# A change to a kernel

A Trainium2 kernel in Tile. Each change is traced through the code before it is run; then its result is given, and at the end why.

## The inputs

From the reference program:

~~~python
D_MODEL = 1024
BATCH = 1
SEQ = 512
DEPTH = 1
D_MIX = 2 * D_MODEL
D_ML = D_MIX // 2
N_ML_HEADS = 4
ML_HEAD_DIM = D_ML // N_ML_HEADS
QK_CONV = 4
ML_CHUNK = 128
D_CV = D_MIX - D_ML
CV_KERNEL = 31
N_IN = 2 * D_ML + D_ML + D_ML + 2 * N_ML_HEADS + 2 * D_CV
D_FF = ((8 * D_MODEL // 3 + 127) // 128) * 128
FFN_KERNEL = 3
N_MOD = 6
EPS = 1e-6
kernel_name = "hymba_style_mlstm_conformer_convffn_block"
_drawn_inputs = setup_inputs
def setup_inputs(seed: int = 0) -> dict:
    key = jax.random.key(seed)
    ks = jax.random.split(key, 24)
    def nrm(k, shape, scale):
        return jax.random.normal(k, shape, jnp.float32) * scale
    def gain(k, shape):
        return 1.0 + nrm(k, shape, 0.05)
    Ly = DEPTH
    fbias = jnp.linspace(3.0, 6.0, N_ML_HEADS, dtype=jnp.float32)[None, :] + nrm(ks[9], (Ly, N_ML_HEADS), 0.1)
    return {
        "x": nrm(ks[0], (BATCH, SEQ, D_MODEL), 1.0),
        "c": nrm(ks[1], (BATCH, D_MODEL), 1.0),
        "ada_w": nrm(ks[2], (Ly, D_MODEL, N_MOD * D_MODEL), 0.5 * D_MODEL ** -0.5),
        "ada_b": nrm(ks[3], (Ly, N_MOD * D_MODEL), 0.02),
        "mix_pre_g": gain(ks[4], (Ly, D_MODEL)),
        "mix_post_g": gain(ks[5], (Ly, D_MODEL)),
        "w_in": nrm(ks[6], (Ly, D_MODEL, N_IN), D_MODEL ** -0.5),
        "qk_conv_w": nrm(ks[7], (Ly, QK_CONV, 2 * D_ML), QK_CONV ** -0.5),
        "qk_conv_b": nrm(ks[8], (Ly, 2 * D_ML), 0.02),
        "igate_b": nrm(ks[10], (Ly, N_ML_HEADS), 0.1),
        "fgate_b": fbias,
        "ml_norm_g": gain(ks[11], (Ly, D_ML)),
        "cv_dw_w": nrm(ks[12], (Ly, CV_KERNEL, D_CV), CV_KERNEL ** -0.5),
        "cv_dw_b": nrm(ks[13], (Ly, D_CV), 0.02),
        "cv_ln_g": gain(ks[14], (Ly, D_CV)),
        "cv_ln_b": nrm(ks[15], (Ly, D_CV), 0.02),
        "w_out": nrm(ks[16], (Ly, D_MIX, D_MODEL), D_MIX ** -0.5),
        "ffn_pre_g": gain(ks[17], (Ly, D_MODEL)),
        "ffn_post_g": gain(ks[18], (Ly, D_MODEL)),
        "ffn_up": nrm(ks[19], (Ly, D_MODEL, 2 * D_FF), D_MODEL ** -0.5),
        "ffn_conv_w": nrm(ks[20], (Ly, FFN_KERNEL, 2 * D_FF), FFN_KERNEL ** -0.5),
        "ffn_conv_b": nrm(ks[21], (Ly, 2 * D_FF), 0.02),
        "ffn_down": nrm(ks[22], (Ly, D_FF, D_MODEL), D_FF ** -0.5),
    }
def setup_inputs(seed=0):
    import zlib
    import numpy as np
    out = dict(_drawn_inputs(seed))
    spreads = {}
    factors = {'mix_pre_g': 3.764,
     'mix_post_g': 3.507,
     'qk_conv_b': 64.0,
     'igate_b': 200.0,
     'ml_norm_g': 5.96,
     'cv_dw_b': 6.54,
     'cv_ln_g': 4.35,
     'cv_ln_b': 22.314,
     'ffn_pre_g': 3.004,
     'ffn_post_g': 3.99,
     'ffn_conv_b': 7.391}
    for name, (base, spread) in spreads.items():
        noise = np.random.default_rng([zlib.crc32(name.encode()), seed]).standard_normal(out[name].shape)
        drawn = base * np.exp(spread * noise) if base else spread * noise
        out[name] = __import__('jax').numpy.asarray(drawn.astype(out[name].dtype))
    for name, factor in factors.items():
        out[name] = (out[name] * factor).astype(out[name].dtype)
    return out
~~~

## The kernel

This version passes the check below. Parts that the changes do not touch are left out, as marked.

~~~python
from contextlib import ExitStack, contextmanager
import numpy as np
import concourse.bass as bass
import concourse.tile as tile
from concourse import mybir
from concourse._compat import with_exitstack
from concourse.masks import make_identity
F32 = mybir.dt.float32
F32R = mybir.dt.float32r
BF16 = mybir.dt.bfloat16
AF = mybir.ActivationFunctionType
ALU = mybir.AluOpType
PSUM = bass.MemoryType.PSUM
P = 128
D = 1024
T = 512
KT = D // P
NT = T // P
H = 4
DH = 256
DFF = 2816
NF = DFF // P
# ... lines 23 to 30 left out
RAWS = 2
VEC = {}
# ... lines 33 to 43 left out
def decoder_layer(ctx, tc, w_glu0, x, xT, c, adaT, vecs, w_glu, w_qko, w_v0, w_v, w_out, w_up, w_down, out):
    nc = tc.nc
    V, S, G, PE = nc.vector, nc.scalar, nc.gpsimd, nc.tensor
    const = ctx.enter_context(tc.tile_pool(name="const", bufs=1))
    slots = ctx.enter_context(tc.tile_pool(name="slots", bufs=SLOTS))
    wpool = ctx.enter_context(tc.tile_pool(name="wpool", bufs=WSLOTS))
    raws = ctx.enter_context(tc.tile_pool(name="raws", bufs=RAWS))
    upool = ctx.enter_context(tc.tile_pool(name="upool", bufs=1))
    dram = ctx.enter_context(tc.tile_pool(name="dram", bufs=1, space=bass.MemoryType.DRAM))
    adas = ctx.enter_context(tc.tile_pool(name="adas", bufs=ADAS))
    vpool = ctx.enter_context(tc.tile_pool(name="vpool", bufs=2))
    cvs = ctx.enter_context(tc.tile_pool(name="cvs", bufs=CVS))
    small = ctx.enter_context(tc.tile_pool(name="small", bufs=6))
    psum = ctx.enter_context(tc.tile_pool(name="psum", bufs=1, space=PSUM))
    @contextmanager
    def in_order():
# ... lines 60 to 64 left out
        for ins in traced[a:]:
            if ins.engine in (V.engine, S.engine, G.engine):
# ... lines 67 to 70 left out
    def slot(name, dt=F32):
        return slots.tile([P, T], dt, tag="t", name=name)
    def mmbank(name):
        return psum.tile([P, T], F32, tag="mm", bufs=4, name=name)
    def atbank(name):
        return psum.tile([P, T], F32, tag="at", bufs=2, name=name)
# ... lines 77 to 79 left out
    def cvbank(name):
        return cvpool[0].tile([P, T], F32, tag="cv", name=name)
    ident = const.tile([P, P], F32, name="ident")
    make_identity(nc, ident)
    ones = const.tile([P, P], F32, name="ones")
    V.memset(ones, 1.0)
    tri = const.tile([P, P], F32, name="tri")
    G.affine_select(out=tri, in_=ones, pattern=[[1, P]], compare_op=ALU.is_ge, fill=0.0, base=0, channel_multiplier=-1)
    cmask = const.tile([P, P], F32, name="cmask")
    V.memset(cmask, 0.0)
    G.affine_select(out=cmask, in_=cmask, pattern=[[1, P]], compare_op=ALU.is_ge, fill=1e30, base=0, channel_multiplier=-1)
    zero = const.tile([P, 1], F32, name="zero")
    V.memset(zero, 0.0)
    mhalf = const.tile([P, NT], F32, name="mhalf")
    V.memset(mhalf, -0.5)
    vec = const.tile([P, NVEC], F32, name="vec")
    cb = const.tile([P, D], F32, name="cb")
# ... lines 97 to 99 left out
    xn = [[slot(f"xn{tt}_{hf}") for hf in range(2)] for tt in range(NT)]
# ... lines 101 to 112 left out
    first_silu = const.tile([P, 1], F32, name="first_silu")
    S.activation(first_silu, zero, AF.Silu)
    mod = const.tile([P, 48], F32, name="mod")
# ... lines 116 to 128 left out
    def w_split(src, name, pool=None, tag="w", eng=None):
# ... lines 130 to 134 left out
        (eng or G).tensor_tensor(out=lo[:, :n], in0=src, in1=hi[:, :n].bitcast(F32), op=ALU.subtract)
        return hi, lo
    def w_load(view, name, pool=None, tag="w"):
        n = view.shape[1]
        r = raws.tile([P, 2048], F32, tag="raw", name=name)
# ... lines 140 to 145 left out
    def mm3(ps, a, b, start, stop):
        PE.matmul(ps, a[0], b[0], start=start, stop=False)
        PE.matmul(ps, a[0], b[1], start=False, stop=False)
        PE.matmul(ps, a[1], b[0], start=False, stop=stop)
    def colsum(acc, n, name):
        ps = atbank(name)
# ... lines 152 to 154 left out
    def bcast(col, n, name, bank=atbank):
        ps = bank(name)
# ... lines 157 to 159 left out
    def rms_bcast(ps, n, scale, name, bank=atbank):
# ... lines 161 to 164 left out
        G.tensor_tensor(out=r[:, :m], in0=t[:, :m], in1=mhalf[:, :m], op=ALU.pow)
# ... lines 166 to 170 left out
    def first_load(k):
        r = raws.tile([P, 2048], F32, tag="raw", name=f"ada{k}")
        for i in range(2):
            nc.sync.dma_start(r[:, i * D : (i + 1) * D], adaT[k][:, i * D : (i + 1) * D])
        first.append(r)
# ... lines 176 to 179 left out
    xjunks = [slot(f"xjunk{hf}") for hf in range(2)]
    TURNED = KT // 2
    def x_turn(tt, xs):
        dg = slot(f"dg{tt}")[:, :P]
# ... lines 184 to 187 left out
    xT_ps = [mmbank(f"xT{j}") for j in range(TURNED)]
    rb_ps = atbank("rb")
    last = None
    for tt in range(NT):
        if tt == 2:
            bp1 = const.tile([P, KT], F32, name="bp1")
            V.tensor_scalar(out=bp1, in0=vcols("ada_b", 0, 2 * KT).rearrange("p (j two) -> p j two", two=2)[:, :, 0], scalar1=1.0, scalar2=None,
                            op0=ALU.add)
            g32 = const.tile([P, KT], F32, name="g32")
# ... lines 197 to 200 left out
        if tt == 1:
            S.activation(cb, cps, AF.Silu)
            cspool.__exit__(None, None, None)
            cvpool.append(ctx.enter_context(tc.tile_pool(name="cvpool", bufs=2, space=PSUM)))
# ... lines 205 to 208 left out
        G.tensor_tensor(out=last[:, 1:], in0=last[:, :1], in1=mhalf[:, :1], op=ALU.pow)
    x_turn(NT - 1, last)
    rb = slot("rb_s")
    part = {}
    def ada_sum(k, i):
        if i == 0:
            part[k] = small.tile([P, 2], F32, tag="adap", name=f"adap{k}")
        junk = small.tile([P, D], BF16, tag="junk", bufs=1, name=f"junk{k}_{i}")
        V.scalar_tensor_tensor(out=junk, in0=first[k][:, i * D : (i + 1) * D], scalar=1.0, in1=cb, op0=ALU.mult, op1=ALU.mult,
                               accum_out=part[k][:, i : i + 1])
    for i in range(2):
        ada_sum(0, i)
    xr = [slot(f"xr{j}") for j in range(KT)]
# ... lines 222 to 226 left out
    def u_tiles(name):
        hi = upool.tile([P, KT, T], F32R, tag="uh", name=f"{name}h")
        lo = upool.tile([P, KT, T], F32R, tag="ul", name=f"{name}l")
        return hi, lo, [(hi[:, j, :], lo[:, j, :]) for j in range(KT)]
    _, _, u = u_tiles("u")
# ... lines 232 to 241 left out
    banks0 = [mmbank(f"glu{i}") if i < 4 else atbank(f"glu{i}") if i < 6 else cvbank(f"glu{i}") for i in range(G0)]
    def passes(wk, k, which):
        for a, b in ((0, 0), (1, 0), (0, 1)):
            for i in which:
                PE.matmul(banks0[i], blk(wk, i)[a], u[k][b], start=k == 0 and a == b, stop=False)
    for k in range(KT):
# ... lines 248 to 262 left out
        V.tensor_scalar(out=gs, in0=part[k][:, :1], scalar1=bp1[:, k : k + 1], scalar2=g32[:, k : k + 1], op0=ALU.add, op1=ALU.mult)
        V.tensor_scalar(out=sh, in0=part[k][:, 1:], scalar1=vcol("ada_b", 2 * k + 1), scalar2=None, op0=ALU.add)
# ... lines 265 to 300 left out
        else:
            for i, ps in enumerate(banks0):
                mm3(ps, blk(wk, i), u[k], False, k == KT - 1)
    opening.__exit__(None, None, None)
    for i, ps in enumerate(banks0):
# ... lines 306 to 310 left out
    def glu_gate(i):
        t = slot(f"gt{i}")
# ... lines 313 to 315 left out
    def proj(ps, pieces, off):
        for k in range(KT):
            mm3(ps, blk(pieces, off + k), u[k], k == 0, k == KT - 1)
    for i in range(G0 // 2):
        glu_gate(i)
    for i in range(G0 // 2, KT):
        glu_weights(i)
        for half in range(2):
            ps = mmbank(f"glu{i}_{half}")
# ... lines 325 to 327 left out
    cvw = const.tile([P, CK * KT], F32, name="cvw")
# ... lines 329 to 331 left out
    gz = const.tile([P, NT, 2 * H], F32, name="gz")
    GB = 2 * H
    def make_v(h):
        n = DH + (0 if h else GB)
        wv = []
        for q in range(0, KT, 4):
            r = raws.tile([P, 2048], F32, tag="raw", name=f"wv{h}_{q}")
# ... lines 339 to 343 left out
            else:
                wv += [tuple(w[:, :n] for w in w_split(r[:, i * n : (i + 1) * n], f"wv{h}_{q + i}")) for i in range(4)]
        dt = F32R if h in SPLIT else F32
        va = vpool.tile([P, 2 * T + 8], dt, tag="vh", name=f"v{h}").rearrange("p (c n) -> p c n", c=NT)
        V.tensor_copy(va[:, :, DH:], ones[:, None, :2].to_broadcast([P, NT, 2]))
        vs[h] = [va[:, cc, :] for cc in range(NT)]
        if h in SPLIT:
            vl = [slot(f"vl{h}_{i}", F32R) for i in range(2)]
            vl = [vl[cc // 2][:, (cc % 2) * DH : (cc % 2 + 1) * DH] for cc in range(NT)]
            vs[h] = [(va[:, cc, :], vl[cc]) for cc in range(NT)]
        banks = [mmbank(f"v{h}_{tt}") for tt in range(NT)]
        for tt, ps in enumerate(banks):
            ts = slice(tt * P, (tt + 1) * P)
            for k in range(KT):
                mm3(ps[:, :n], (u[k][0][:, ts], u[k][1][:, ts]), wv[k], k == 0, k == KT - 1)
            if h == 0:
                V.tensor_tensor(out=gz[:, tt, :], in0=ps[:, DH : DH + GB], in1=vcols("gate_b", 0, GB), op=ALU.add)
            S.activation(va[:, tt, :DH], ps[:, :DH], AF.Copy)
            if h in SPLIT:
                V.tensor_tensor(out=vl[tt], in0=ps[:, :DH], in1=va[:, tt, :DH].bitcast(F32), op=ALU.subtract)
            if tt > 1:
                yield
    def pair(z, hi, lo):
# ... lines 367 to 369 left out
    def conv4(ps, i, name):
        t = slot(f"{name}c")
        w = lambda tap: vcol("qk_conv_w", tap * 16 + i)
        S.activation(t, ps, AF.Identity, bias=vcol("qk_conv_b", i), scale=w(3))
# ... lines 374 to 377 left out
    ghalf = const.tile([P, KT], F32, name="ghalf")
# ... lines 379 to 383 left out
    def head_load(h):
        pieces = []
        for part in range(3):
            pieces += w_load(w_qko[3 * h + part], f"wqko{h}_{part}")
        heads[h] = (pieces, [], [], [])
    def head_proj(h, i):
        pieces, qs, ks, so = heads[h]
        ps = mmbank(f"qko{h}_{i}")
        proj(ps, pieces, i * KT)
        e = 2 * h + i % 2
        if i < 2:
            qs.append(conv4(ps, e, f"q{h}_{i}"))
        elif i < 4:
            ks.append(conv4(ps, 8 + e, f"k{h}_{i}"))
        else:
            t = slot(f"so{h}_{i}")
            S.activation(t, ps, AF.Tanh, scale=0.5)
            so.append(t)
# ... lines 402 to 404 left out
    def attention(h):
        _, qs, ks, so = heads[h]
# ... lines 407 to 409 left out
        for cc in range(NT):
            n = NS[cc]
            sp = atbank(f"s{h}_{cc}")
            for d in range(2):
                if two:
                    mm3(sp[:, :n], [z[:, cc * P : (cc + 1) * P] for z in ks[d]], [z[:, cc * P :] for z in qs[d]], d == 0, d == 1)
# ... lines 416 to 418 left out
            if two:
                E[h][cc] = pair(E[h][cc], *halves_e[cc])
# ... lines 421 to 424 left out
        hn = [slot(f"hn{h}_{i}") for i in range(2)]
        for tt in range(NT):
            o = atbank(f"o{h}_{tt}")
# ... lines 428 to 445 left out
        G.tensor_tensor(out=dm, in0=dm, in1=dm, op=ALU.mult)
        G.tensor_tensor(out=ssq, in0=ssq, in1=dm, op=ALU.add)
        G.tensor_tensor(out=fac, in0=ssq, in1=mhalf, op=ALU.pow)
# ... lines 449 to 452 left out
        for e in range(2):
            tp = atbank(f"hT{h}_{e}")
# ... lines 455 to 459 left out
            hi, lo = slot(f"hh{h}_{e}", F32R), slot(f"hl{h}_{e}", F32R)
# ... lines 461 to 464 left out
    for _ in make_v(0):
        pass
    def g16(name):
        return const.tile([P, NT, H], F32, name=name)
    fpre = gz[:, :, H : 2 * H]
    fa, fe, fu, fl, fr, lf = (g16(f"g_{i}") for i in ("fa", "fe", "fu", "fl", "fr", "lf"))
    S.activation(fa, fpre, AF.Abs)
    S.activation(fe, fa, AF.Exp, scale=-1.0)
    V.tensor_scalar(out=fu, in0=fe, scalar1=1.0, scalar2=None, op0=ALU.add)
    S.activation(fl, fu, AF.Ln)
    V.reciprocal(fr, fu)
    V.scalar_tensor_tensor(out=fa, in0=fu, scalar=-1.0, in1=fe, op0=ALU.add, op1=ALU.subtract)
    V.tensor_tensor(out=fr, in0=fr, in1=fa, op=ALU.mult)
    V.tensor_tensor(out=fl, in0=fl, in1=fr, op=ALU.subtract)
    V.scalar_tensor_tensor(out=lf, in0=fpre, scalar=0.0, in1=fl, op0=ALU.min, op1=ALU.subtract)
# ... lines 480 to 487 left out
    Ms = const.tile([P, T], F32R, name="Ms")
    V.memset(Ms.bitcast(F32), 0.0)
    rowsel = const.tile([P, H], F32R, name="rowsel")
    V.tensor_tensor(out=rowsel, in0=ident[:, :H], in1=ident[:, LOW : LOW + H], op=ALU.add)
    def make_E(h):
        mb = atbank(f"Mb{h}")
        PE.matmul(mb, rowsel[:, h : h + 1].to_broadcast([P, P]), Ms, start=True, stop=True)
        md = slot(f"Md{h}")
# ... lines 496 to 507 left out
    fps = atbank("fcum")
# ... lines 509 to 515 left out
    aps = atbank("aT")
    for tt in range(NT):
        PE.matmul(aps[:H, tt * P : (tt + 1) * P], ga[:, tt, :], ident, start=True, stop=True)
    Mr = slot("Mr")[:H, :]
# ... lines 520 to 523 left out
    mps = atbank("mtok")
# ... lines 525 to 534 left out
    gains = const.tile([P, 4 * KT], F32, name="gains")
    rows_d = [dram.tile([D], F32, tag=f"row{i}", name=f"row_d{i}") for i in range(4)]
    def send_rows(a, n, queue=nc.scalar):
        ps = mmbank(f"gT{a}") if a == KT else atbank(f"gT{a}")
        PE.transpose(ps[:n, :P], gains[:, a : a + n], ident)
        t = slot(f"gTs{a}")[:, :P]
# ... lines 541 to 543 left out
    def row(i, make, name, queue=nc.scalar):
        rows = make(name) if make is not cvtile else [make(f"{name}r{hf}") for hf in range(2)]
        for hf, r in enumerate(rows):
# ... lines 547 to 557 left out
    def token_factor(sq, name):
# ... lines 559 to 561 left out
        G.tensor_tensor(out=r, in0=t, in1=mhalf[:, :1], op=ALU.pow)
# ... lines 563 to 567 left out
    msq = const.tile([P, 2 * NT], F32, name="msq")
    def wo_rows(hf, g):
        return w_load(w_out[hf, g], f"wo{hf}_{g}")
    mixa = [mmbank(f"mixa{tt}") for tt in range(NT)]
    def mix_first(n):
# ... lines 573 to 575 left out
        for tt, ps in enumerate(mixa):
            mm3(ps, (hy[k][0][:, tok(tt)], hy[k][1][:, tok(tt)]), wo[0][n % 4], n == 0, n == 2 * KT - 1)
    ys = [None] * KT
    ysum = const.tile([P, T], F32, name="ysum")
    ysq = const.tile([P, T], F32, name="ysq")
    last_tap = [None]
    def cv_block(j, behind=None):
        tc.cur_priority += LATER
        cp = cvbank(f"cv{j}")
# ... lines 585 to 587 left out
        for d in range(1, SIDE + 1):
# ... lines 589 to 592 left out
            if side is not None:
                G.tensor_tensor(out=side[:, d:], in0=side[:, d:], in1=t[:, d:], op=ALU.add)
# ... lines 595 to 604 left out
        if side is not None:
            G.tensor_tensor(out=y, in0=y, in1=side, op=ALU.add)
        ys[j] = y
        if j:
# ... lines 609 to 613 left out
            if j > 1:
                G.tensor_tensor(out=ysq, in0=ysq, in1=dl, op=ALU.add)
            G.tensor_tensor(out=ysum, in0=mean_of, in1=y, op=ALU.add)
# ... lines 617 to 619 left out
    def norm_mean():
        tot = cvbank("ytot")
# ... lines 622 to 629 left out
    def norm_sums():
        yr.append(colsum(ysq, T, "ry_s"))
    def norm_rows():
        yb = rms_bcast(yr[0], T, 1.0 / D, "ry", cvbank)
        for j in range(KT):
            V.tensor_tensor(out=ys[j], in0=ys[j], in1=yb, op=ALU.mult)
            S.activation(ys[j], ys[j], AF.Silu, bias=vcol("cv_ln_b", j), scale=vcol("cv_ln_g", j))
            hi, lo = slot(f"yh{j}", F32R), slot(f"yl{j}", F32R)
# ... lines 638 to 640 left out
    for h in range(H - 1):
# ... lines 642 to 656 left out
        if h + 1 in SPLIT:
            for zs in heads[h + 1][1:3]:
                zs[:] = [pair(z, slot(f"qkh{h}", F32R), slot(f"qkl{h}", F32R)) for z in zs]
# ... lines 660 to 665 left out
        for _ in steps:
# ... lines 667 to 693 left out
    for _ in steps:
        pass
    spare.append(upool.tile([P, KT, T], F32, tag="ul", name="spare"))
# ... lines 697 to 703 left out
    mg = [slot(f"mg{tt}") for tt in range(NT)]
    x1 = [[slot(f"x1_{tt}_{hf}") for hf in range(2)] for tt in range(NT)]
# ... lines 706 to 710 left out
    for tt, ps in enumerate(mixa):
        V.tensor_tensor(out=mg[tt], in0=ps, in1=g1r[0], op=ALU.mult)
        sq_sum(ps, msq[:, 2 * tt : 2 * tt + 1], f"mixa{tt}")
    banks = [atbank(f"mixb{tt}") if tt < 2 else cvbank(f"mixb{tt}") for tt in range(NT)]
    for n_, k in enumerate(MIX[:KA]):
        if n_ % 4 == 0:
            wo = wo_rows(1, n_ // 4)
        for tt, ps in enumerate(banks):
            mm3(ps, (hy[k][0][:, tok(tt)], hy[k][1][:, tok(tt)]), wo[n_ % 4], n_ == 0, False)
# ... lines 720 to 723 left out
    HT = T // 2
    u2h = upool.tile([P, 2, KT, HT], F32R, tag="uh", name="u2h")
    u2l = upool.tile([P, 2, KT, HT], F32R, tag="ul", name="u2l")
    uns = {}
    def chain_sums(tt):
        ps = banks[tt]
# ... lines 730 to 734 left out
    def chain_x(tt, r):
        xsq = small.tile([P, 2], F32, tag="xsq", name=f"xsq{tt}")
        for hf, m in enumerate((mg[tt], uns[tt][1])):
            V.scalar_tensor_tensor(out=x1[tt][hf], in0=m, scalar=r, in1=x1[tt][hf], op0=ALU.mult, op1=ALU.add)
            sq_sum(x1[tt][hf], xsq[:, hf : hf + 1], f"x1_{tt}_{hf}")
        for hf, un in enumerate(uns[tt]):
            V.tensor_tensor(out=un, in0=x1[tt][hf], in1=gs2r[hf], op=ALU.mult)
        return token_factor(xsq, f"rf{tt}")
    def chain_u(tt, r):
        for hf, un in enumerate(uns[tt]):
            V.scalar_tensor_tensor(out=un, in0=un, scalar=r, in1=sh2r[hf], op0=ALU.mult, op1=ALU.add)
    turned = {}
    def turn_tile(tt):
        turned[tt] = [atbank(f"xT{tt}_{hf}") for hf in range(2)]
# ... lines 749 to 751 left out
    def turn_out(tt):
        for hf, tp in enumerate(turned[tt]):
            js = slice(NT * hf, NT * (hf + 1))
            part = tp.rearrange("p (j t) -> p j t", j=NT)
            hi, lo = (z[:, tt // 2, js, (tt % 2) * P : (tt % 2 + 1) * P] for z in (u2h, u2l))
            S.activation(hi, part, AF.Copy)
            last_lo[0] = V.tensor_tensor(out=lo, in0=part, in1=hi.bitcast(F32), op=ALU.subtract)
    def mix_last(tt, a, b):
        for n_, k in enumerate(MIX[KA:]):
            if a <= n_ < b:
                mm3(banks[tt], (hy[k][0][:, tok(tt)], hy[k][1][:, tok(tt)]), wo[n_], False, n_ == 2 * KT - KA - 1)
    def raw_up(i):
        r = raws.tile([P, 2048], F32, tag="raw", name=f"wup{i}")
# ... lines 765 to 767 left out
    def up_split(i, r, pool, tag):
        q = len(up_w[i])
        up_w[i].append(w_split(r[:, q * T : (q + 1) * T], f"wup{i}_{q * T}", pool, tag, V))
    NE = 3
    early = []
    def up_half(th, i, only=None):
        for half, ps in enumerate(early[i]):
            if only not in (None, half):
                continue
            for k in range(KT):
                mm3(ps[:, th * HT : (th + 1) * HT], blk(up_w[i], half * KT + k), (u2h[:, th, k, :], u2l[:, th, k, :]), k == 0, k == KT - 1)
    up_w = {0: w_load(w_up[0], "wup0", slots, "t")}
    raw1 = raw_up(1)
    send_rows(KT, 2 * KT, nc.sync)
    gs2r = row(1, cvtile, "gs2", nc.sync)
    sh2r = row(2, cvtile, "sh2", nc.sync)
    raw2 = raw_up(2)
    early += [[mmbank(f"up{i}_{half}") for half in range(2)] for i in range(2)]
    with in_order():
        for tt in range(3):
            mix_last(tt, 0, 2 * KT - KA)
        up_split(1, raw1, slots, "t")
        r = chain_sums(0)
        up_split(1, raw1, slots, "t")
        r = chain_x(0, r)
        chain_u(0, r)
        turn_tile(0)
        mix_last(3, 0, 7)
        r = chain_sums(1)
        up_split(1, raw1, slots, "t")
        r = chain_x(1, r)
        chain_u(1, r)
        turn_out(0)
        turn_tile(1)
        mix_last(3, 7, 2 * KT - KA)
        r = chain_sums(2)
        turn_out(1)
        r = chain_x(2, r)
        up_split(1, raw1, slots, "t")
        chain_u(2, r)
        up_half(0, 0)
        turn_tile(2)
        r = chain_sums(3)
        up_split(2, raw2, wpool, "w")
        r = chain_x(3, r)
        up_split(2, raw2, wpool, "w")
        chain_u(3, r)
        up_half(0, 1)
        up_split(2, raw2, wpool, "w")
        early.append([cvbank(f"up2_{half}") for half in range(2)])
        up_half(0, 2, 0)
        turn_tile(3)
        turn_out(2)
        up_split(2, raw2, wpool, "w")
        turn_out(3)
    up_half(0, 2, 1)
    for i in range(NE):
        up_half(1, i)
    for tt in range(NT):
        for hf in range(2):
            nc.scalar.dma_start(x1_d[tt][hf], x1[tt][hf])
    def halves(z):
        return z.rearrange("p (h t) -> p h t", h=2)
    def conv3(ps, i, name):
        t = cvtile(f"{name}c")
        w = lambda tap: vcol("ffn_conv_w", tap * 44 + i)
        S.activation(t, ps, AF.Identity, bias=vcol("ffn_conv_b", i), scale=w(2))
        for d in range(1, 3):
            V.scalar_tensor_tensor(out=t[:, d:], in0=ps[:, : T - d], scalar=w(2 - d), in1=t[:, d:], op0=ALU.mult, op1=ALU.add)
        return t
    NM = NF // 2
    g2_d = [dram.tile([P, 3 * HT], F32, tag=f"g2d{m}", name=f"g2d{m}") for m in range(NM)]
    t2_d = [dram.tile([P, T], F32, tag=f"t2d{m}", name=f"t2d{m}") for m in range(NM)]
    pairs = []
    turn, held = [], [False]
    def behind_turn(op):
        if held[0]:
            tc.add_manual_dep(op.ins, turn[-1].ins.name, mybir.DependencyInfo(mybir.DependencyClass.NoSync, mybir.DependencyReason.DATA),
                              reason="order on VectorE")
    def split(src, hi, lo):
        S.activation(hi, src, AF.Copy)
        behind_turn(V.tensor_tensor(out=lo, in0=src, in1=hi.bitcast(F32), op=ALU.subtract))
    def form_sums(m, F):
        a11, a21, a12, a22 = (F[:, b * HT : (b + 1) * HT] for b in range(4))
        s1, s2 = ysum[:, :HT], ysum[:, HT:]
        s4 = ysq[:, (m % 2) * HT : (m % 2 + 1) * HT]
        V.tensor_tensor(out=s1, in0=a21, in1=a22, op=ALU.add)
# ... lines 855 to 868 stand in the diff
    own_d = [dram.tile([P, 4 * T], F32, tag=f"own{m}", name=f"own{m}") for m in range(SPILLED)]
    B11, B21, B12, B22 = ([(u2h[:, th, kh * NT + k, :], u2l[:, th, kh * NT + k, :]) for k in range(NT)] for th, kh in ((0, 0), (0, 1), (1, 0), (1, 1)))
    tforms = {n: [] for n in ("t1", "t2", "t3", "t4")}
    def flat(z):
        return z.rearrange("p k t -> p (k t)")
    def token_forms(j):
        full = {}
        for n, th, kh in (("b12", 1, 0), ("b11", 0, 0), ("b22", 1, 1), ("b21", 0, 1)):
            ks = slice(kh * NT + 2 * j, kh * NT + 2 * j + 2)
            full[n] = slot(f"{n}_{j}")
            G.tensor_tensor(out=full[n], in0=flat(u2h[:, th, ks, :]).bitcast(F32), in1=flat(u2l[:, th, ks, :]).bitcast(F32), op=ALU.add)
        b11, b12, b21, b22 = (full[n] for n in ("b11", "b12", "b21", "b22"))
        V.tensor_tensor(out=b22, in0=b22, in1=b12, op=ALU.subtract)
        V.tensor_tensor(out=b12, in0=b12, in1=b11, op=ALU.subtract)
        V.tensor_tensor(out=b11, in0=b22, in1=b11, op=ALU.add)
        V.tensor_tensor(out=b21, in0=b21, in1=b11, op=ALU.subtract)
        for n, z in (("t1", b12), ("t3", b22), ("t2", b11), ("t4", b21)):
            hi, lo = slot(f"{n}h{j}", F32R), slot(f"{n}l{j}", F32R)
            split(z, hi, lo)
            tforms[n] += [tuple(y[:, h * HT : (h + 1) * HT] for y in (hi, lo)) for h in range(2)]
    up_raw = []
    def up_load(i, order):
        if not up_raw:
            up_raw.extend(raws.tile([P, 2048], F32, tag="raw", name=f"wups{n}") for n in range(2))
        for q in order:
            nc.sync.dma_start(quarter(up_raw[i % 2], q), quarter(w_up[i], q))
    def quarter(r, b):
        return r[:, b * T : (b + 1) * T]
    def added_split(src, name):
        hi, lo = (wpool.tile([P, T], F32R, tag="w", name=f"{name}{n}") for n in "hl")
        S.activation(hi, src, AF.Copy)
        S.activation(lo, src, AF.Copy, scale=-1.0)
        G.dma_start(lo, src, accum_op=ALU.add)
        return hi, lo
    def form_product(ps, w, b, start, stop):
        for k in range(NT):
            a = tuple(z[:, k * P : (k + 1) * P] for z in w)
            for n, (x, y) in enumerate(((a[0], b[k][0]), (a[0], b[k][1]), (a[1], b[k][0]))):
                PE.matmul(ps, x, y, start=start and k == 0 and n == 0, stop=stop and k == NT - 1 and n == 2, skip_group_check=True)
    sforms = {}
    def first_products(i):
        X, Z, W = mmbank(f"upx{i}"), mmbank(f"upz{i}"), atbank(f"upw{i}")
        w = sforms[i]
        form_product(X[:, :HT], w["p1"], B11, True, False)
        form_product(Z[:, :HT], w["p7"], tforms["t3"], True, False)
        form_product(X[:, HT:], w["p5"], tforms["t1"], False, True)
        form_product(W[:, :HT], w["p6"], tforms["t2"], True, True)
        return X, Z, W
    def between(i, X, Z, W):
        p15, u2 = slot(f"p15_{i}"), slot(f"u2_{i}")[:, :HT]
        S.activation(p15[:, HT:], X[:, HT:], AF.Copy)
        S.activation(p15[:, :HT], W[:, :HT], AF.Copy)
        V.tensor_tensor(out=u2, in0=X[:, :HT], in1=p15[:, :HT], op=ALU.add)
        V.tensor_tensor(out=Z[:, :HT], in0=Z[:, :HT], in1=u2, op=ALU.add)
        V.tensor_tensor(out=X[:, HT:], in0=X[:, HT:], in1=u2, op=ALU.add)
        V.tensor_tensor(out=Z[:, HT:], in0=Z[:, :HT], in1=p15[:, HT:], op=ALU.add)
    def last_products_up(X, Z, w):
        form_product(X[:, :HT], w["p2"], B21, False, True)
        form_product(X[:, HT:], w["p3"], B22, False, True)
        form_product(Z[:, :HT], w["p4"], tforms["t4"], False, True)
    def plain_half(ps, pieces, off):
        for k in range(KT):
            mm3(halves(ps), blk(pieces, off + k), (u2h[:, :, k, :], u2l[:, :, k, :]), k == 0, k == KT - 1)
        return ps
    def plain_unit(i):
        if i < NE:
            return early[i]
        if i < 4:
            pieces = w_load(w_up[i], f"wup{i}")
        else:
            r = raws.tile([P, 2048], F32, tag="raw", name=f"wup{i}")
            nc.sync.dma_start(r, w_up[i])
            pieces = [added_split(quarter(r, q), f"wup{i}_{q}") for q in range(4)]
        bank = cvbank if i == SUNITS[0] - 1 else mmbank
        return [plain_half(bank(f"up{i}_{half}"), pieces, half * KT) for half in range(2)]
    def unit_out(i, a, g, F):
        S.activation(g, g, AF.Silu)
        V.tensor_tensor(out=F[:, (i % 2) * T : (i % 2 + 1) * T], in0=a, in1=g, op=ALU.mult)
    def ada_fetch(i):
        r = adas.tile([P, D], F32, tag="ada", name=f"ada_{i}")
        nc.scalar.dma_start(r, adaT[i // 2][:, (i % 2) * D : (i % 2 + 1) * D])
        return r
    def ada_add(i, r):
        junk = small.tile([P, D], BF16, tag="junk", bufs=1, name=f"junk_{i}")
        V.scalar_tensor_tensor(out=junk, in0=r, scalar=1.0, in1=cb, op0=ALU.mult, op1=ALU.mult, accum_out=mod[:, i : i + 1])
    def own_out(m):
        for n, pair in enumerate(pairs[m]):
            for e, z in enumerate(pair):
                nc.scalar.dma_start(own_d[m][:, (2 * n + e) * T : (2 * n + e + 1) * T], z.bitcast(F32))
    g2 = []
    MS = SUNITS[0] // 2
    Fs = {}
    def open_F(m):
        Fs[m] = vpool.tile([P, 2 * T + 8], F32, tag="vh", name=f"F{m}")
# ... lines 963 to 969 stand in the diff
            hi, lo = wpool.tile([P, T], F32R, tag="w", name=f"{name}h"), wpool.tile([P, T], F32R, tag="w", name=f"{name}l")
            split(r[b], hi, lo)
            out[name[:2]] = (hi, lo)
        return out
    def load1(m, q=None):
        if q is None:
            r = wd_raw(m, 1)
            nc.sync.dma_start(r[:, T:], w_down[m][:, T:])
            q = [quarter(r, b) for b in range(4)]
        else:
            for b in range(1, 4):
                nc.sync.dma_start(q[b], quarter(w_down[m], b))
        loaded[m] = q
    def forms1(m):
        t3, b11, b12, b22 = loaded[m]
# ... lines 985 to 995 stand in the diff
            pa, pg = plain_unit(i)
            if m < MS - 1:
                unit_out(i, conv3(pa, i, f"fa{i}"), conv3(pg, NF + i, f"fg{i}"), Fs[m])
            elif i % 2 == 0:
                even = pa, pg
            if i in (3, 4):
                token_forms(i - 3)
        if m < MS - 1:
            form_sums(m, Fs[m])
            form_parts(m, Fs[m])
            own_out(m)
    up_load(2 * MS, (0, 2, 3, 1))
    up_load(2 * MS + 1, range(4))
    def places(i):
        return [quarter(up_raw[i % 2], q) for q in range(4)]
    def weight_form(i, name, z, how=w_split):
        sforms.setdefault(i, {})[name] = how(z, f"wup{i}_{name}")
    def value_part(i, n):
        return added_split(places(i)[n], f"wup{i}_{n}")
    with in_order():
        i = 2 * MS
        fetched = [ada_fetch(40 + n) for n in range(2)]
        a11, a12, a21, a22 = places(i)
        weight_form(i, "p1", a11)
        V.tensor_tensor(out=a11, in0=a11, in1=a21, op=ALU.subtract)
        V.tensor_tensor(out=a21, in0=a21, in1=a22, op=ALU.add)
        weight_form(i, "p7", a11)
        weight_form(i, "p5", a21)
        ea = conv3(even[0], i - 2, f"fa{i - 2}")
        V.tensor_tensor(out=a11, in0=a22, in1=a11, op=ALU.subtract)
        weight_form(i, "p6", a11)
        eg = conv3(even[1], NF + i - 2, f"fg{i - 2}")
        value = [value_part(i + 1, n) for n in range(2)]
        unit_out(i - 2, ea, eg, Fs[MS - 1])
        before = i - 1, conv3(pa, i - 1, f"fa{i - 1}"), pg
        for m in range(MS, NM):
            i, j = 2 * m, 2 * m + 1
            more_to_come = m + 1 < NM
            open_F(m)
            banks = first_products(i)
            if not more_to_come:
                for n in (1, 2):
                    load1(n, [slot(f"wd1_{n}_{b}") for b in range(4)])
            pa = plain_half(cvbank(f"up{j}_0"), value, 0)
            s4 = slot(f"s4_{m}")
            V.tensor_tensor(out=s4, in0=a12, in1=a11, op=ALU.subtract)
            weight_form(i, "p2", a12, added_split)
# ... lines 1043 to 1062 stand in the diff
                load1(0, [slot("wd1_0t"), early_raw[:, :T], early_raw[:, T:], slot("wd1_0b")])
            if m == NM - 1:
                wide = adas.tile([P, D], F32, tag="ada", name="g2r")
                g2.append(row(3, lambda n: [wide[:, :T], wide[:, T:]], "g2"))
            ada = [(40 + 2 * (m - MS) + n, fetched[n]) for n in range(2)] if m < MS + 4 else []
            if more_to_come:
                weight_form(i + 2, "p1", a11)
# ... lines 1070 to 1078 stand in the diff
                value = [value_part(j + 2, 0)]
                V.tensor_tensor(out=a11, in0=a22, in1=a11, op=ALU.subtract)
            if m - 1 < SPILLED:
                own_out(m - 1)
            X, Z, _ = banks
# ... lines 1084 to 1097 stand in the diff
                fetched = [ada_fetch(42 + 2 * (m - MS) + n) for n in range(2)]
            if m == MS + 4:
# ... lines 1100 to 1126 stand in the diff
        nc.sync.dma_start(r[:, :T], w_down[m][:, :T])
        nc.sync.dma_start(r[:, T : 2 * T], w_down[m][:, 3 * T :])
        nc.sync.dma_start(r[:, 2 * T : 3 * T], t2_d[m])
    def forms2(m):
# ... lines 1131 to 1167 stand in the diff
            for which in ("p1", "p5", "p7", "p6"):
                prod1(m, which)
    for which in ("p1", "p5", "p6", "p7"):
        for m in range(M1, NM):
            prod1(m, which)
        if which == "p1":
            sp1 = [slot(f"sp1_{q}") for q in range(2)]
            for q in range(2):
                S.activation(sp1[q], p1[q], AF.Copy)
        elif which == "p5":
            sp5 = [slot(f"sp5_{q}") for q in range(2)]
            for q in range(2):
                S.activation(sp5[q], p5[q], AF.Copy)
        elif which == "p6":
            su = [slot(f"su_{q}") for q in range(2)]
            for q in range(2):
                V.tensor_tensor(out=su[q], in0=p6[q], in1=sp1[q], op=ALU.add)
            for q in range(2):
                V.tensor_tensor(out=p5[q], in0=p5[q], in1=su[q], op=ALU.add)
        else:
            for q in range(2):
                V.tensor_tensor(out=p7[q], in0=p7[q], in1=su[q], op=ALU.add)
            for q in range(2):
                turn.append(V.tensor_tensor(out=sp5[q], in0=p7[q], in1=sp5[q], op=ALU.add))
    def prod2(m, which, q):
        a12, a22, s4 = g2[m]
        ps, form, w = {"p2": (p1, a12, "b2"), "p3": (p5, s4, "b4"), "p4": (p7, a22, "t4")}[which]
        a, b = part(form, q), w2[m][w]
        for i, (x, y) in enumerate(((a[0], b[0]), (a[0], b[1]), (a[1], b[0]))):
            PE.matmul(ps[q], x, y, start=False, stop=m == NM - 1 and i == 2, skip_group_check=True)
    for q in range(2):
        sq_sum(sp5[q], fsq[:, 2 * (2 + q) + 1 : 2 * (2 + q) + 2], f"c22_{q}")
    for q in range(2):
        V.tensor_tensor(out=sp5[q], in0=sp5[q], in1=g2r[1], op=ALU.mult)
    xrs = []
    for m in range(NM):
        if m >= G2A:
            held[0] = m > G2A
            g2[m] = forms_g2(m)
        held[0] = m >= G2A
        w2[m] = forms2(m)
        if M2 - NT <= m < M2:
            tt = m - M2 + NT
            xrs.append([cvtile(f"xr{tt}_{hf}") if tt < 2 else slot(f"xr{tt}_{hf}") for hf in range(2)])
            for hf in range(2):
                nc.sync.dma_start(xrs[tt][hf], x1_d[tt][hf])
        if m + 3 < NM:
            load2(m + 3)
        if m + 5 < NM:
            load_g2(m + 5)
        if 0 < m < M2:
            for which in ("p2", "p3", "p4"):
                for n in (0, 1) if m == 1 else (m,):
                    for q in range(2):
                        prod2(n, which, q)
    def last_products(tt):
        for which in ("p2", "p3") if tt < 2 else ("p4",):
            for m in range(M2, NM):
                prod2(m, which, tt % 2)
    def last(tt, hf):
        if tt >= 2:
            return p7[tt % 2] if hf == 0 else sp5[tt % 2]
        return (p5 if hf else p1)[tt]
    def last_square(tt, hf):
        sq_sum(last(tt, hf), fsq[:, 2 * tt + hf : 2 * tt + hf + 1], f"dn{tt}_{hf}")
    scaled = {(2 + q, 1): sp5[q] for q in range(2)}
    def last_scale(tt, hf):
        scaled[tt, hf] = m = slot(f"fo{tt}_{hf}")
        V.tensor_tensor(out=m, in0=last(tt, hf), in1=g2r[hf], op=ALU.mult)
    def last_factor(tt):
        return token_factor(fsq[:, 2 * tt : 2 * tt + 2], f"ro{tt}")
    def last_out(tt, r, hf):
        m = scaled[tt, hf]
        V.scalar_tensor_tensor(out=m, in0=m, scalar=r, in1=xrs[tt][hf], op0=ALU.mult, op1=ALU.add)
        (nc.scalar if hf else nc.sync).dma_start(out[tok(tt), hf * T : (hf + 1) * T], m)
    with in_order():
        last_products(2)
        last_products(3)
        last_square(2, 0)
        r2 = last_factor(2)
# ... lines 1248 to 1271 left out
def _layout(i):
# ... lines 1273 to 1292 left out
    parts = [vecs[n] if n in vecs else vec(f(n)[0]) for n in VEC]
# ... lines 1294 to 1296 left out
    return {
# ... lines 1298 to 1302 left out
        "vecs": c_(np.concatenate(parts, 1)),
# ... lines 1304 to 1308 left out
        "w_up": tiles(f("ffn_up")[0], [b * DFF + j * P for j in range(NF) for b in range(2)], 2),
        "w_down": c_(f("ffn_down")[0].reshape(NF // 2, 2, P, 2, T).transpose(0, 2, 1, 3, 4).reshape(NF // 2, P, 4, T)[:, :, [2, 0, 1, 3]]
                     .reshape(NF // 2, P, 2 * D)),
    }
def kernel(**inputs):
# ... lines 1314 to 1317 left out
    for name, a in _layout(inputs).items():
        arrays[f"in_{name}"] = a
        args.append(nc.dram_tensor(f"in_{name}", a.shape, mybir.dt.from_np(a.dtype), kind="ExternalInput").ap())
# ... lines 1321 to 1327 left out
~~~

## The check

Each version is built for the chip and then run in the instruction-level simulator with its race detector on. The run must end, and the outputs must be finite and agree with the reference within bounds. A version can fail by a data race, a semaphore race, a deadlock, NaN or inf, wrong values, a read of memory that it has not written, or a refusal by the build. The simulator fills memory that was never written with NaN and refuses most reads of bytes that still belong to an earlier tile. Tile gives a tile its slot at its first write; tiles of one tag take their slots in the order in which the code first writes them, while other ready work may be reordered; a deadlock over slots is found when the kernel is built.

## Change 1, to the kernel above

~~~diff
--- before.py
+++ after.py
@@ -855,14 +855,18 @@
         V.tensor_tensor(out=a21, in0=a11, in1=a21, op=ALU.subtract)
         V.tensor_tensor(out=s2, in0=s1, in1=a11, op=ALU.subtract)
         V.tensor_tensor(out=s4, in0=a12, in1=s2, op=ALU.subtract)
-    def form_parts(m, F):
+    def form_highs(m, F):
         pairs.append([(slot(f"fh{m}_{n}", F32R), slot(f"fl{m}_{n}", F32R)) for n in range(2)])
         for (hi, _), z in zip(pairs[m], (F[:, :T], ysum)):
             S.activation(hi, z, AF.Copy)
         nc.scalar.dma_start(g2_d[m][:, :T], F[:, T : 2 * T])
         nc.scalar.dma_start(g2_d[m][:, T:], ysq[:, (m % 2) * HT : (m % 2 + 1) * HT])
+    def form_lows(m, F):
         for (hi, lo), z in zip(pairs[m], (F[:, :T], ysum)):
             V.tensor_tensor(out=lo, in0=z, in1=hi.bitcast(F32), op=ALU.subtract)
+    def form_parts(m, F):
+        form_highs(m, F)
+        form_lows(m, F)
     SUNITS = tuple(range(8, NF, 2))
     SPILLED = 4
     ORDER = [*range(SPILLED, NM), *range(SPILLED)]
@@ -963,7 +967,7 @@
     w_down = [w_down[m] for m in ORDER]
     loaded = {}
     def wd_raw(m, n):
-        return raws.tile([P, 2048], F32, tag="raw", name=f"wd{n}_{m}") if m % 4 < 2 else more[:, m % 2, :]
+        return raws.tile([P, 2048], F32, tag="raw", name=f"wd{n}_{m}") if (m - 3) % 4 < 2 else more[:, m % 2, :]
     def parts(r, names):
         out = {}
         for name, b in names:
@@ -985,11 +989,42 @@
         V.tensor_tensor(out=t3, in0=b22, in1=b12, op=ALU.subtract)
         V.tensor_tensor(out=b12, in0=b12, in1=b11, op=ALU.subtract)
         V.tensor_tensor(out=b22, in0=b22, in1=b12, op=ALU.subtract)
-    def parts1(m):
-        r = loaded.pop(m)
-        w1[m] = parts(r, [(f"b1_{m}", 1), (f"t1_{m}", 2), (f"t3_{m}", 0), (f"t2_{m}", 3)])
-        nc.sync.dma_start(t2_d[m], r[3])
+    def part_b(m):
+        w1[m] = {"b1": added_split(loaded[m][1], f"b1_{m}")}
+    def parts1(m, a=0, b=3):
+        r = loaded.pop(m) if b == 3 else loaded[m]
+        names = [] if m in w1 else [(f"b1_{m}", 1)]
+        names += [(f"t1_{m}", 2), (f"t3_{m}", 0), (f"t2_{m}", 3)][a:b]
+        w1[m] = w1.get(m, {}) | parts(r, names)
+        if b == 3:
+            nc.sync.dma_start(t2_d[m], r[3])
     w1 = {}
+    again = {}
+    def reload(m):
+        again[m] = [(slot(f"fh{m}_{n}b", F32R), slot(f"fl{m}_{n}b", F32R)) for n in range(2)]
+        for n, pair in enumerate(again[m]):
+            for e, z in enumerate(pair):
+                G.dma_start(z.bitcast(F32), own_d[m][:, (2 * n + e) * T : (2 * n + e + 1) * T])
+    M1 = NM - 2
+    M2 = NM - 3
+    fsq = const.tile([P, 2 * NT], F32, name="fsq")
+    def load_g2(m):
+        nc.sync.dma_start(kept[:, m % 5, :], g2_d[ORDER[m]])
+    def part(form, q):
+        return tuple(z[:, q * P : (q + 1) * P] for z in form)
+    def halves_of(pair):
+        return [tuple(z[:, h * HT : (h + 1) * HT] for z in pair) for h in range(2)]
+    def prod1(m, which):
+        (a11, s3), (s1, s2) = (halves_of(z) for z in pairs[m])
+        ps, form, w = {"p1": (p1, a11, "b1"), "p5": (p5, s1, "t1"), "p7": (p7, s3, "t3"), "p6": (p6, s2, "t2")}[which]
+        for q in range(2):
+            mm3(ps[q], part(form, q), w1[m][w], m == 0, m == NM - 1)
+    def opened_products():
+        for m in range(3):
+            for which in [("p1", "p5", "p7"), ("p1", "p5", "p7", "p6"), ("p1", "p5", "p7", "p6")][m]:
+                if m == 1 and which == "p7":
+                    prod1(0, "p6")
+                prod1(m, which)
     for m in range(MS):
         open_F(m)
         for i in (2 * m, 2 * m + 1):
@@ -1043,20 +1078,22 @@
             weight_form(i, "p4", a22)
             bj, ba, bg = before
             bg = conv3(bg, NF + bj, f"fg{bj}")
-            weight_form(i, "p3", s4, added_split)
+            weight_form(i, "p3", s4)
             if more_to_come:
                 for n, q in ((i, 2), (i, 0), (j, 0), (i, 3), (j, 1), (i, 1)):
                     up_load(n + 2, (q,))
             unit_out(bj, ba, bg, Fs[m - 1])
             gate = [value_part(j, 2)]
             form_sums(m - 1, Fs[m - 1])
+            between(i, *banks)
             if not more_to_come:
                 forms1(0)
-            between(i, *banks)
             gate.append(value_part(j, 3))
             if more_to_come:
                 up_load(j + 2, (2, 3))
-            form_parts(m - 1, Fs[m - 1])
+            form_highs(m - 1, Fs[m - 1])
+            if more_to_come:
+                form_lows(m - 1, Fs[m - 1])
             if m == NM - 2:
                 send_rows(3 * KT, KT)
                 early_raw = adas.tile([P, D], F32, tag="ada", name="wd1_0")
@@ -1070,9 +1107,14 @@
                 V.tensor_tensor(out=a11, in0=a11, in1=a21, op=ALU.subtract)
                 V.tensor_tensor(out=a21, in0=a21, in1=a22, op=ALU.add)
             else:
+                part_b(0)
+            va = conv3(pa, j, f"fa{j}")
+            if not more_to_come:
                 parts1(0)
                 forms1(1)
-            va = conv3(pa, j, f"fa{j}")
+                part_b(1)
+                for n in (3, 4):
+                    load1(n)
             if more_to_come:
                 weight_form(i + 2, "p7", a11)
                 weight_form(i + 2, "p5", a21)
@@ -1084,14 +1126,14 @@
             last_products_up(X, Z, sforms[i])
             pg = plain_half(cvbank(f"up{j}_1"), gate, 0)
             vx, vz = conv3(X, i, f"fa{i}"), conv3(Z, NF + i, f"fg{i}")
+            if not more_to_come:
+                parts1(1, 0, 2)
             if more_to_come:
                 weight_form(i + 2, "p6", a11)
                 value.append(value_part(j + 2, 1))
             for n, r in ada[:1]:
                 ada_add(n, r)
             unit_out(i, vx, vz, Fs[m])
-            if not more_to_come:
-                parts1(1)
             for n, r in ada[1:]:
                 ada_add(n, r)
             if m < MS + 3:
@@ -1100,27 +1142,37 @@
                 ada_done(40, 48)
                 gain(3, 40, "ffn_post_g")
             before = j, va, pg
+        p1 = [atbank(f"p1_{q}") for q in range(2)]
+        p5 = [mmbank(f"p5_{q}") for q in range(2)]
+        p6 = [cvbank(f"p6_{q}") for q in range(2)]
+        p7 = [mmbank(f"p7_{q}") for q in range(2)]
+        more = upool.tile([P, 2, 2048], F32, tag="uh", name="wdmore")
+        kept = upool.tile([P, 5, 3 * HT], F32, tag="ul", name="g2kept")
+        load1(5)
         bj, ba, bg = before
-        unit_out(bj, ba, conv3(bg, NF + bj, f"fg{bj}"), Fs[NM - 1])
-        form_sums(NM - 1, Fs[NM - 1])
-        form_parts(NM - 1, Fs[NM - 1])
+        bg = conv3(bg, NF + bj, f"fg{bj}")
+        part_b(2)
+        parts1(1, 2)
+        forms1(2)
+        unit_out(bj, ba, bg, Fs[NM - 1])
+        parts1(2)
+        opened_products()
+        for m in range(3, 6):
+            forms1(m)
+            part_b(m)
+            parts1(m)
+            load1(m + 3)
+            if m == 3:
+                form_lows(NM - 2, Fs[NM - 2])
+            elif m == 4:
+                form_sums(NM - 1, Fs[NM - 1])
+                form_parts(NM - 1, Fs[NM - 1])
+            if m > 4:
+                reload(m - 5)
+                load_g2(m - 5)
+            for which in ("p1", "p5", "p7", "p6"):
+                prod1(m, which)
     g2r = g2[0]
-    def reload(m):
-        pairs.append([(slot(f"fh{m}_{n}b", F32R), slot(f"fl{m}_{n}b", F32R)) for n in range(2)])
-        for n, pair in enumerate(pairs[-1]):
-            for e, z in enumerate(pair):
-                G.dma_start(z.bitcast(F32), own_d[m][:, (2 * n + e) * T : (2 * n + e + 1) * T])
-    pairs = pairs[SPILLED:]
-    g2_d = [g2_d[m] for m in ORDER]
-    M1 = NM - 2
-    M2 = NM - 3
-    fsq = const.tile([P, 2 * NT], F32, name="fsq")
-    p1 = [atbank(f"p1_{q}") for q in range(2)]
-    p5 = [mmbank(f"p5_{q}") for q in range(2)]
-    p6 = [cvbank(f"p6_{q}") for q in range(2)]
-    p7 = [mmbank(f"p7_{q}") for q in range(2)]
-    more = upool.tile([P, 2, 2048], F32, tag="uh", name="wdmore")
-    kept = upool.tile([P, 5, 3 * HT], F32, tag="ul", name="g2kept")
     def load2(m):
         r = wd_raw(m + NM, 2)
         loaded[m] = [quarter(r, b) for b in range(3)]
@@ -1131,37 +1183,25 @@
         r = loaded.pop(m)
         behind_turn(V.tensor_tensor(out=r[2], in0=r[0], in1=r[2], op=ALU.subtract))
         return parts(r, [(f"b2_{m}", 0), (f"b4_{m}", 1), (f"t4_{m}", 2)])
-    def load_g2(m):
-        nc.sync.dma_start(kept[:, m % 5, :], g2_d[m])
     def forms_g2(m):
         r = kept[:, m % 5, :]
         h, l, s = slot(f"g2h{m}", F32R), slot(f"g2l{m}", F32R), slot(f"s4{m}", F32R)
         split(r[:, :T], h, l)
         split(r[:, T:], s[:, :HT], s[:, HT:])
         return [(h[:, :HT], l[:, :HT]), (h[:, HT:], l[:, HT:]), (s[:, :HT], s[:, HT:])]
-    def part(form, q):
-        return tuple(z[:, q * P : (q + 1) * P] for z in form)
-    def halves_of(pair):
-        return [tuple(z[:, h * HT : (h + 1) * HT] for z in pair) for h in range(2)]
-    def prod1(m, which):
-        (a11, s3), (s1, s2) = (halves_of(z) for z in pairs[m])
-        ps, form, w = {"p1": (p1, a11, "b1"), "p5": (p5, s1, "t1"), "p7": (p7, s3, "t3"), "p6": (p6, s2, "t2")}[which]
-        for q in range(2):
-            mm3(ps[q], part(form, q), w1[m][w], m == 0, m == NM - 1)
     G2A = 3
     w2, g2 = {}, {}
-    for m in range(SPILLED):
-        reload(m)
-    for m in range(NM):
-        if m > 1:
-            forms1(m)
-            parts1(m)
+    for m in range(6, NM):
+        forms1(m)
+        parts1(m)
+        if m - 5 < SPILLED:
+            reload(m - 5)
         if m + 3 < NM:
             load1(m + 3)
         else:
             load2(m + 3 - NM)
-        if m < 5:
-            load_g2(m)
+        if m < NM - 1:
+            load_g2(m - 5)
         if m >= NM - G2A:
             g2[m - NM + G2A] = forms_g2(m - NM + G2A)
         if m < M1:
~~~

### Trace

**Step 1. The diff, hunk by hunk.**
- `form_parts` is split into `form_highs` (two `slot` pairs, ScalarE copies, two DMAs to `g2_d`) and `form_lows` (VectorE subtracts from `F` and `ysum`).
- `wd_raw` tests `(m - 3) % 4 < 2` to choose `raws` or `more`.
- `part_b` is new. `parts1(m, a, b)` becomes resumable. `again`/`reload`, `M1`, `M2`, `fsq`, `load_g2` (now `g2_d[ORDER[m]]`), `part`, `halves_of` and `prod1` move up, and `opened_products` is new.
- Unit loop: `p3` uses `w_split`; `between` comes before `forms1(0)`; the lows of block 9 are postponed; `part_b(0)`, `part_b(1)`, `load1(3)`, `load1(4)` and `parts1(1, 0, 2)` are added.
- After the loop, still in the block: banks `p1`/`p5`/`p6`/`p7`, `more` (tag "uh"), `kept` (tag "ul"), `load1(5)`, and products for 0 to 5.
- Removed: the old `reload`, `pairs = pairs[SPILLED:]`, and the reordering of `g2_d`.
- The loop over first products starts at 6, and `reload(m - 5)` sits inside it.

**Step 2. `form_highs` and `form_lows`.** Constants: `NM` = 11, `SUNITS[0]` = 8, so `MS` = 4, and `ORDER` = [4,…,10,0,1,2,3]. At m = 10, `form_highs(9)` runs without lows. Is `ysum` overwritten before `form_lows(9)`? `form_sums(10)` sits in the `elif m == 4` trip, after `form_lows(NM - 2, …)` at m = 3, and both are VectorE operations of an in-order block. `vpool` has 2 buffers for `F9` and `F10`, and nothing opens a third. Closed.

**Step 3. `wd_raw`.** Indices 3, 4 use raws; 5, 6 use `more[1]`, `more[0]`; 7, 8 raws; 9, 10 `more[1]`, `more[0]`; 11, 12 raws (`load2`); 13 uses `more[1]`. Neighbours never share a half. `load1(5)` stands after `more` is created. The raws tiles for 3 and 4 need `up_raw` released; its readers for units 20 and 21 (`weight_form`, `value_part(j, 3)`) all stand earlier. No cycle here.

**Step 4. `parts1`.** m = 1: `part_b` sets b1, `parts1(1, 0, 2)` adds t1 and t3, `parts1(1, 2)` adds t2 and pops. m = 6: `m in w1` is false, so b1 is included. Every key that `prod1` needs exists before its call. `part_b(0)` reads `loaded[0][1]`, b11, which `forms1` never writes.

**Step 5. `load_g2`.** Trip m = 5 loads 0, and trips 6 to 9 load 1 to 4. Each reads `g2_d[ORDER[m]]`, blocks 4 to 8. The remap removed from the list is carried inside the function, so these bytes match the permuted `w_down`.

**Step 6. Which activations does `prod1` read?** `w_down = [w_down[m] for m in ORDER]` is unchanged, so `w1[0]` belongs to block 4. `prod1` reads `for z in pairs[m]`. Formerly `pairs = pairs[SPILLED:]` after four appended reloads made `pairs[0]` block 4 and `pairs[7]` the reloaded block 0. That line is gone. `form_highs` appends blocks 0 to 10 in natural order, and `reload` now writes `again[m]`. Does anything read `again`? `prod1` does not, nor does any other printed line. So `prod1(0)` multiplies block 0's activations with block 4's weights, and every later index is mismatched likewise. If it ran, the sums would be wrong.

**Step 7. Can it still be built?** A tile keeps its slot until all its accessors are done. Pairs of blocks 0 to 3 used to end with `own_out(m)`, whose DMAs copy them to DRAM. Now `prod1(0)` to `prod1(3)` read those same tiles. `prod1(0)` needs `w1[0]`, formed by `part_b(0)` in trip m = 10. Those 4 × 4 = 16 slots therefore stay held through trips 4 to 9, as do the pairs of blocks 4 onward.

Count at trip m = 9, `form_highs(8)` and `form_lows(8)`:
- pairs of blocks 0 to 8: 9 × 4 = 36 tiles of 2 KiB;
- `tforms`: 4 names × 2 values of j × hi/lo = 16 tiles, all read again by trip 10's products (`t3`, `t1`, `t2`, `t4`).

Could trip 10's products run earlier and free the forms? `first_products(20)` needs `weight_form(i + 2, "p7", …)`, whose `a11` is made by a VectorE subtract that stands after `form_lows(8)` in the in-order block, so no. 52 slots must be live, that is 106,496 bytes, before `s4`, `p15` and `u2`.

**Step 8. Can `SLOTS` be 52?** Its value is left out, but the passing version had to fit, so it can be bounded per partition:
- `raws`: 2 × 8192 = 16,384;
- `upool`: "uh" and "ul", 16,384 each = 32,768;
- `vpool`: 2 × 1032 × 4 = 8256;
- const: `cb` 4096; `Ms`, `ysum`, `ysq` 2048 each; `ident`, `ones`, `tri`, `cmask` 512 each: 12,288;
- `wpool`: `make_v` holds 8 pieces × hi/lo, all needed by each token's k loop: at least 16 × 2048 = 32,768;
- `adas`: `early_raw` and `wide` are both live in the last trip: at least 8192;
- `junk`: 2048.

The sum is 112,704. Adding 106,496 gives 219,200 bytes. The Trainium skill's SBUF page gives 224 KiB less 16 KiB of descriptor scratch, about 208 KiB. The excess is about 6,400 bytes if the kernel keeps those 16 KiB of scratch, before `vec`, `cvs`, the other small tiles and the remaining constants. The pool therefore likely cannot have 52 slots.

**Step 9. Following the wait.** The write of a later `fh`/`fl` tile waits for a slot. The slots it needs are held by pairs 0 to 3 until `prod1(0)` and its followers. Those need `part_b(0)`, whose ScalarE copies stand behind that same write in `in_order`. That is a closed cycle over slots, found when the kernel is built.

**Step 10. Remaining places.** `p1` and its fellows take at, mm and cv banks freed after `between`, `last_products_up` and the convolutions. `p6` reuses the banks of `pa` and `pg`, whose last reads are the two `conv3` calls ahead of `opened_products`. The `again` tiles are written and never read, which adds a passing demand only. `weight_form(i, "p3", s4)` with `w_split` subtracts on GpSimd from SBUF operands, which is legal.

**Step 11. Weighing.** One omission, the lost remap of `pairs`, gives two consequences. Wrong values would appear only in a run. The slot cycle comes first, at build, on every schedule that keeps the in-order block. The forecast is a deadlock over the `slots` pool, with wrong values as the outcome if the slots somehow sufficed.

Verdict before the run: it deadlocks (chance of passing: 3 in 100).

### Result

The version deadlocked.

~~~text
DeadlockException: Deadlock detected!
Tile s4_8_6218 (needed by I-6219, InstTensorTensor from kernel.py::1076) is waiting for a slot of tag 't' of pool 'slots' (bufs=44); all of that tag's slots are held by fh0_0_4579, fh0_1_4581, fh1_0_4714, fh1_1_4716, fh2_0_4925, fh2_1_4927, fh3_0_5269, fh3_1_5271, fh4_0_5523, fh4_1_5525, fh5_0_5773, fh5_1_5775, fh6_0_6023, fh6_1_6025, fl0_0_4580, fl0_1_4582, fl1_0_4715, fl1_1_4717, fl2_0_4926, fl2_1_4928, fl3_0_5270, fl3_1_5272, fl4_0_5524, fl4_1_5526, fl5_0_5774, fl5_1_5776, fl6_0_6024, fl6_1_6026, t1h0_4694, t1h1_4823, t1l0_4695, t1l1_4824, t2h0_4702, t2h1_4831, t2l0_4703, t2l1_4832, t3h0_46 [cut]
If the tiles on a line above must be live at the same time, raise bufs= for their tag or give some of them another tag.
  line 1362, in kernel: with tile.TileContext(nc, schedule_with_timeline_sim=True) as tc:
~~~

## Trying a fix

Steps 6 and 7 found it: `prod1` reads `pairs[m]`. The visible holders, `fh0` to `fl6`, are 28 slots; with 16 `tforms` tiles (list cut) they fill bufs=44, so `s4_8` waits. `prod1` needs block `ORDER[m]`, taken from `again` once reloaded.

~~~diff
--- before.py
+++ after.py
@@ -1016,5 +1016,6 @@
         return [tuple(z[:, h * HT : (h + 1) * HT] for z in pair) for h in range(2)]
     def prod1(m, which):
-        (a11, s3), (s1, s2) = (halves_of(z) for z in pairs[m])
+        n = ORDER[m]
+        (a11, s3), (s1, s2) = (halves_of(z) for z in (again[n] if n in again else pairs[n]))
         ps, form, w = {"p1": (p1, a11, "b1"), "p5": (p5, s1, "t1"), "p7": (p7, s3, "t3"), "p6": (p6, s2, "t2")}[which]
         for q in range(2):
~~~

Indices 0 to 6 now read blocks 4 to 10 and 7 to 10 read `again[0]` to `again[3]`, so the early pairs end at `own_out`. Trip 8 needs 16 pair tiles and 16 `tforms` tiles, well under 44. After the loop, seven pairs plus four reloads make at most 44 tiles, as before the change. The earlier `wpool` demand, with 24 tiles formed before `opened_products`, is the remaining risk; PE can free block 0's `b1`, `t1` and `t3` tiles without later forms. Chance of passing: 83 in 100.

The patched version passed the check.

The pass confirms that the version with the two patched lines builds and gives correct values in the simulator; it was not run on a chip. It does not prove single hunks of the change or the `wpool` estimate. The patch cures the fault and takes back no part of the change. `reload` could instead store its tiles in `pairs[m]`, with `prod1` reading `pairs[ORDER[m]]`; that form was not run.

## Why change 1 failed

A slot becomes free only after its tile's last accessor. The rule comes from the way Tile releases tiles, and the message shows it at work. Before the change, `pairs = pairs[SPILLED:]` ran ahead of every call of `prod1`. That made `own_out` the last reader of the spilled blocks, and the products took those blocks from the reloaded tiles.

On a chip. The build stops while the instructions are being ordered, so no program exists and nothing reaches a chip.

The trace in hindsight. The forecast was right. Steps 6 and 7 decided it: the lost remap makes `prod1` hold the spilled pairs.

Step 9 is false in "The write of a later `fh`/`fl` tile waits for a slot": the waiting tile is `s4_8`, in trip 8. Step 7's 52 is the demand at trip 9, which the build never reached. Step 6 is false in "after four appended reloads": in the earlier version `pairs = pairs[SPILLED:]` ran first and the loop over `reload(m)` appended afterwards. The resulting indices, block 4 at 0 and the reloaded block 0 at 7, are as it states.

Step 8 bounded the left-out `SLOTS` by a space sum. The message prints `bufs=44` and settles that doubt.

The wrong values that step 6 foresaw, from block 0's activations with block 4's weights and `again` never read, were not run. The patched version does not have that mismatch, because the same lookup pairs each block with its own weights.

To carry over. When a change moves reads ahead of a list's re-slicing, or drops the re-slicing, evaluate the index for the first trips: a late reader of a spilled tile keeps its slot until that read. Then count the held slots of that tag trip by trip, at each first write and not only at the largest group.
